# A change to a kernel

A Trainium2 kernel in Tile. Each change is traced through the code before it is run; then its result is given, and at the end why.

## The inputs

From the reference program:

~~~python
D_MODEL = 1024
BATCH = 1
SEQ = 512
DEPTH = 2
N_MIXERS = 2
SSM_GROUP = 16
SSM_GROUPS = D_MODEL // SSM_GROUP
SSM_STATE = 64
CONV_WIDTH = 3
FFN_HIDDEN = ((8 * D_MODEL + 3 * 256 - 1) // (3 * 256)) * 256
N_SSM_LAYERS = (DEPTH + 1) // 2
N_CONV_LAYERS = DEPTH // 2
RMS_EPS = 1e-6
DT_MIN = 1e-3
DT_MAX = 1e-1
kernel_name = "hybrid_s5_shortconv_adaln"
_drawn_inputs = setup_inputs
def setup_inputs(seed: int = 0) -> dict:
    key = jax.random.key(seed)
    ks = jax.random.split(key, 24)
    D, G, P, H, F = D_MODEL, SSM_GROUPS, SSM_STATE, SSM_GROUP, FFN_HIDDEN
    nrm = jax.random.normal
    x = nrm(ks[0], (BATCH, SEQ, D), jnp.float32)
    c = nrm(ks[1], (BATCH, D), jnp.float32)
    norm1_g = 1.0 + 0.02 * nrm(ks[2], (DEPTH, D), jnp.float32)
    norm2_g = 1.0 + 0.02 * nrm(ks[3], (DEPTH, D), jnp.float32)
    w_ada = 0.5 * D ** -0.5 * nrm(ks[4], (DEPTH, D, 6 * D), jnp.float32)
    b_ada = 0.01 * nrm(ks[5], (DEPTH, 6 * D), jnp.float32)
    n_idx = jnp.arange(P, dtype=jnp.float32)
    ssm_a_re = -0.5 + 0.01 * nrm(ks[6], (N_SSM_LAYERS, G, P), jnp.float32)
    ssm_a_im = math.pi * n_idx + 0.01 * nrm(ks[7], (N_SSM_LAYERS, G, P), jnp.float32)
    ssm_log_step = jax.random.uniform(ks[8], (N_SSM_LAYERS, G), jnp.float32,
                                      math.log(DT_MIN), math.log(DT_MAX))
    ssm_b_re = (2 * H) ** -0.5 * nrm(ks[9], (N_SSM_LAYERS, G, P, H), jnp.float32)
    ssm_b_im = (2 * H) ** -0.5 * nrm(ks[10], (N_SSM_LAYERS, G, P, H), jnp.float32)
    ssm_c_re = (2 * P) ** -0.5 * nrm(ks[11], (N_SSM_LAYERS, G, H, P), jnp.float32)
    ssm_c_im = (2 * P) ** -0.5 * nrm(ks[12], (N_SSM_LAYERS, G, H, P), jnp.float32)
    ssm_d = nrm(ks[13], (N_SSM_LAYERS, D), jnp.float32)
    ssm_w_out = D ** -0.5 * nrm(ks[14], (N_SSM_LAYERS, D, 2 * D), jnp.float32)
    conv_w_in = D ** -0.5 * nrm(ks[15], (N_CONV_LAYERS, D, 3 * D), jnp.float32)
    conv_w = CONV_WIDTH ** -0.5 * nrm(ks[16], (N_CONV_LAYERS, CONV_WIDTH, D), jnp.float32)
    conv_w_out = D ** -0.5 * nrm(ks[17], (N_CONV_LAYERS, D, D), jnp.float32)
    w_ffn_in = D ** -0.5 * nrm(ks[18], (DEPTH, D, 2 * F), jnp.float32)
    w_ffn_out = F ** -0.5 * nrm(ks[19], (DEPTH, F, D), jnp.float32)
    final_g = 1.0 + 0.02 * nrm(ks[20], (D,), jnp.float32)
    return {"x": x, "c": c, "norm1_g": norm1_g, "norm2_g": norm2_g,
            "w_ada": w_ada, "b_ada": b_ada,
            "ssm_a_re": ssm_a_re, "ssm_a_im": ssm_a_im, "ssm_log_step": ssm_log_step,
            "ssm_b_re": ssm_b_re, "ssm_b_im": ssm_b_im,
            "ssm_c_re": ssm_c_re, "ssm_c_im": ssm_c_im,
            "ssm_d": ssm_d, "ssm_w_out": ssm_w_out,
            "conv_w_in": conv_w_in, "conv_w": conv_w, "conv_w_out": conv_w_out,
            "w_ffn_in": w_ffn_in, "w_ffn_out": w_ffn_out, "final_g": final_g}
def setup_inputs(seed=0):
    import zlib
    import numpy as np
    out = dict(_drawn_inputs(seed))
    spreads = {}
    factors = {'norm1_g': 4.748,
     'norm2_g': 6.627,
     'b_ada': 3.072,
     'ssm_a_re': 64.0,
     'ssm_a_im': 51.432,
     'ssm_log_step': 58.864,
     'ssm_b_re': 64.0,
     'ssm_b_im': 64.0,
     'ssm_c_re': 64.0,
     'ssm_c_im': 64.0,
     'final_g': 8.783}
    for name, (base, spread) in spreads.items():
        noise = np.random.default_rng([zlib.crc32(name.encode()), seed]).standard_normal(out[name].shape)
        drawn = base * np.exp(spread * noise) if base else spread * noise
        out[name] = __import__('jax').numpy.asarray(drawn.astype(out[name].dtype))
    for name, factor in factors.items():
        out[name] = (out[name] * factor).astype(out[name].dtype)
    return out
~~~

## The kernel

This version passes the check below.

~~~python
import math
from contextlib import ExitStack
import concourse.bass as bass
import concourse.tile as tile
from concourse import mybir
from concourse._compat import with_exitstack
F32 = mybir.dt.float32
F32R = mybir.dt.float32r
I32 = mybir.dt.int32
AF = mybir.ActivationFunctionType
ALU = mybir.AluOpType
AX = mybir.AxisListType
PSUM = bass.MemoryType.PSUM
P = 128
D = 1024
T = 512
TH = T // 2
KD = D // P
F = 2816
FP = F // 256
CH = 8
NC = T // CH
EPS = 1e-6
MAGIC = 12582912.0
LOG2E = 1.4426950408889634
LN2_HI = 0.693359375
LN2_LO = -2.12194440054690583e-4
INV2PI = 0.15915494309189535
TWO_PI = (6.28125, 1.934051513671875e-3, 1.2556659146019570e-6)
PAIRS = D // 256
KB = [(0, 8), (8, 16), (16, 22)]
def f32(ap):
    return ap.bitcast(F32)
class Env:
    pass
def common(tc, ctx):
    nc = tc.nc
    e = Env()
    e.tc, e.nc = tc, nc
    e.V, e.A, e.G, e.PE, e.SP = nc.vector, nc.scalar, nc.gpsimd, nc.tensor, nc.sync
    e.cst = ctx.enter_context(tc.tile_pool(name="cst", bufs=1))
    e.wp = ctx.enter_context(tc.tile_pool(name="wp", bufs=5))
    e.bp = ctx.enter_context(tc.tile_pool(name="bp", bufs=6))
    e.pp = ctx.enter_context(tc.tile_pool(name="pp", bufs=8, space=PSUM))
    def ps(name):
        return e.pp.tile([P, 512], F32, tag="p", name=name)
    def big(name, dt=F32, pool=None):
        return (pool or e.bp).tile([P, 4096], dt, tag="big", name=name)
    def slot(shape, name, dt=F32):
        e.nslot += 1
        return e.wp.tile(shape, dt, tag=("hi", "lo")[e.nslot % 2], name=name)
    e.nslot = 0
    def tt(out, a, b, op, eng=None):
        (eng or e.V).tensor_tensor(out=out, in0=a, in1=b, op=op)
    e.ps, e.big, e.slot, e.tt = ps, big, slot, tt
    e.mul = lambda o, a, b, eng=None: tt(o, a, b, ALU.mult, eng)
    e.add = lambda o, a, b, eng=None: tt(o, a, b, ALU.add, eng)
    e.sub = lambda o, a, b, eng=None: tt(o, a, b, ALU.subtract, eng)
    e.stt = lambda o, a, s, b, op0, op1: e.V.scalar_tensor_tensor(out=o, in0=a, scalar=s, in1=b, op0=op0, op1=op1)
    e.ts = lambda o, a, s1, s2, op0, op1: e.V.tensor_scalar(out=o, in0=a, scalar1=s1, scalar2=s2, op0=op0, op1=op1)
    e.mm = lambda o, l, r, start, stop: e.PE.matmul(out=o, lhsT=l, rhs=r, start=start, stop=stop)
    e.tr = lambda o, i, idn: e.PE.transpose(out=o, in_=i, identity=idn)
    e.cp = lambda o, i: e.A.activation(out=o, in_=i, func=AF.Copy)
    e.vcp = lambda o, i: e.V.tensor_copy(out=o, in_=i)
    e.ident = e.cst.tile([P, P], F32, name="ident")
    e.ones1 = e.cst.tile([P, 2], F32, name="ones1")
    e.xT = e.cst.tile([P, KD, T], F32, name="xT")
    e.cvec = e.cst.tile([P, KD], F32, name="cvec")
    e.vec1 = e.cst.tile([P, 128], F32, name="vec1")
    e.vec2 = e.cst.tile([P, 40], F32, name="vec2")
    e.nst = e.cst.tile([P, 3, 8], F32, name="nst")
    return e
class Weights:
    RAW, BUF, EXTRA = 3, 5, 2
    def __init__(self, e):
        self.wx = None
        self.e, self.src, self.raw, self.t, self.nd, self.np, self.pos = e, [], {}, {}, 0, 0, 0
    def add(self, w, n0, k0, k1):
        self.src.append(w[k0 * P:k1 * P, n0:n0 + 256])
    def dma(self, i):
        while self.nd <= min(i, len(self.src) - 1):
            ap = self.src[self.nd]
            t = self.e.wp.tile([P, ap.shape[0] // P, 256], F32, tag="raw", bufs=self.RAW, name=f"wr{self.nd}")
            self.e.SP.dma_start(out=t, in_=ap.rearrange("(k p) n -> p k n", p=P))
            self.raw[self.nd] = t
            self.nd += 1
    def prep(self, i):
        e = self.e
        while self.np <= min(i, len(self.src) - 1):
            self.dma(self.np)
            r = self.raw.pop(self.np)
            pool = self.wx if self.wx and self.np % (self.BUF + self.EXTRA) < self.EXTRA else e.wp
            hi = pool.tile(list(r.shape), F32R, tag="hi", name=f"wh{self.np}")
            lo = pool.tile(list(r.shape), F32R, tag="lo", name=f"wl{self.np}")
            e.cp(hi, r)
            e.sub(lo, r, f32(hi))
            self.t[self.np] = (hi, lo)
            self.np += 1
            self.dma(self.np + self.RAW - 1)
    def get(self, n):
        self.prep(self.pos + self.BUF + (self.EXTRA if self.wx else 0) - 1)
        r = [self.t.pop(self.pos + i) for i in range(n)]
        self.pos += n
        return r
class Ada:
    def __init__(self, e, order):
        self.e = e
        self.todo = [(i, m, k) for i, m in order for k in range(KD)]
        self.buf, self.fin = None, []
    def step(self, n=1):
        e = self.e
        for _ in range(n):
            if self.fin:
                self.finish()
            if not self.todo:
                return
            i, m, k = self.todo.pop(0)
            if k == 0:
                self.buf = e.big(f"ada{i}{m}").rearrange("p (s n) -> p s n", s=4)
            acc, r = self.buf[:, 0], self.buf[:, 1 + k % 3]
            e.SP.dma_start(out=r, in_=e.w_ada[i, k * P:(k + 1) * P, m * D:(m + 1) * D])
            if k == 0:
                e.V.tensor_scalar_mul(out=acc, in0=r, scalar1=e.cvec[:, 0:1])
            else:
                e.stt(acc, r, e.cvec[:, k:k + 1], acc, ALU.mult, ALU.add)
            if k == KD - 1:
                self.fin.append((i, m, acc))
    def finish(self):
        e = self.e
        while self.fin:
            i, m, acc = self.fin.pop(0)
            ps = e.ps(f"adaps{i}{m}")
            for o in range(KD):
                e.mm(ps[:, o:o + 1], acc[:, o * P:(o + 1) * P], e.ones1[:, 0:1], True, True)
            v, b0 = e.mods[(i, m)], e.VB[(i, m)]
            e.add(v, ps[:, 0:KD], e.vec1[:, b0:b0 + KD])
            if m in (1, 4):
                g0 = e.VN1 if m == 1 else e.VN2[i]
                e.stt(v, v, 1.0, e.vec1[:, g0:g0 + KD], ALU.add, ALU.mult)
def rsqrt_small(e, n, src, scale):
    v, y, t = e.nst[:, 0, 0:n], e.nst[:, 1, 0:n], e.nst[:, 2, 0:n]
    e.ts(v, src, scale, EPS, ALU.mult, ALU.add)
    e.ts(y.bitcast(I32), v.bitcast(I32), -0.5, float(0x5F3759DF), ALU.mult, ALU.add)
    for _ in range(3):
        e.mul(t, y, y)
        e.stt(t, t, -0.5, v, ALU.mult, ALU.mult)
        e.stt(y, t, 1.5, y, ALU.add, ALU.mult)
    return y
@with_exitstack
def hybrid_trunk(ctx: ExitStack, tc, x, c, norm1_g, norm2_g, w_ada, b_ada,
                 ssm_a_re, ssm_a_im, ssm_log_step, ssm_b_re, ssm_b_im, ssm_c_re, ssm_c_im,
                 ssm_d, ssm_w_out, conv_w_in, conv_w, conv_w_out,
                 w_ffn_in, w_ffn_out, final_g, out):
    e = common(tc, ctx)
    nc = tc.nc
    V, A, PE, SP = e.V, e.A, e.PE, e.SP
    e.w_ada = w_ada
    e.args = dict(x=x, c=c, norm1_g=norm1_g, norm2_g=norm2_g, w_ada=w_ada, b_ada=b_ada, a_re=ssm_a_re[0],
                  a_im=ssm_a_im[0], ls=ssm_log_step[0], b=(ssm_b_re[0], ssm_b_im[0]), c_=(ssm_c_re[0], ssm_c_im[0]),
                  d=ssm_d[0], conv_w=conv_w, final_g=final_g)
    e.VB = {(0, 2): 0, (0, 3): 8, (0, 4): 16, (0, 5): 24}
    for m in range(6):
        e.VB[(1, m)] = 32 + 8 * m
    e.VN1, e.VN2, VCW = 80, (88, 96), 104
    e.mods = {k: e.cst.tile([P, KD], F32, name=f"mod{k[0]}{k[1]}") for k in e.VB}
    mods, xT = e.mods, e.xT
    ws = e.ws = Weights(e)
    ada = e.ada = Ada(e, [(0, 4), (0, 3), (0, 5), (1, 1), (1, 0), (1, 2), (1, 4), (1, 3), (1, 5)])
    NH = 2
    wo = ssm_w_out[0]
    for kh in range(2):
        for h in range(2):
            ws.add(wo, h * D, kh * 4, kh * 4 + 4)
    for o in range(1, PAIRS):
        for kh in range(2):
            for h in range(2):
                ws.add(wo, h * D + o * 256, kh * 4, kh * 4 + 4)
    def plan_ffn(i):
        for f in range(FP):
            for kh in range(2):
                for h in range(2):
                    ws.add(w_ffn_in[i], h * F + f * 256, kh * 4, kh * 4 + 4)
            for b, (k0, k1) in enumerate(KB):
                if out_at(b) == f:
                    for o in range(PAIRS):
                        ws.add(w_ffn_out[i], o * 256, k0, k0 + 4)
                        ws.add(w_ffn_out[i], o * 256, k0 + 4, k1)
    def out_at(b):
        return min(KB[b][1] // 2, FP - 1)
    plan_ffn(0)
    for o in range(PAIRS):
        for kh in range(2):
            for s in (1, 2):
                ws.add(conv_w_in[0], s * D + o * 256, kh * 4, kh * 4 + 4)
        for kh in range(2):
            ws.add(conv_w_in[0], o * 256, kh * 4, kh * 4 + 4)
    for o in range(PAIRS):
        for kh in range(2):
            ws.add(conv_w_out[0], o * 256, kh * 4, kh * 4 + 4)
    plan_ffn(1)
    SL = (slice(0, T), slice(0, TH), slice(TH, T))
    def width(s):
        return T if s == 0 else TH
    def acc3(ps, w, kk, n0, r, start, stop):
        wh, wl = w[0][:, kk, n0:n0 + P], w[1][:, kk, n0:n0 + P]
        e.mm(ps, wh, r[0], start, False)
        e.mm(ps, wl, r[0], False, False)
        e.mm(ps, wh, r[1], False, stop)
    def group(units, nk, rhs, s, tiles=None, kouter=False, hook=None, first=True, last=True):
        if tiles is None:
            tiles = [e.ps(f"o{j}") for j in range(2 * len(units))]
        outs = [t[:, 0:width(s)] for t in tiles]
        ks = [(u, kk) for u in range(len(units[0])) for kk in range(units[0][u][0].shape[1])]
        run = lambda j, i: acc3(outs[j], units[j // 2][ks[i][0]], ks[i][1], (j % 2) * P, rhs(i, s),
                                first and i == 0, last and i == len(ks) - 1)
        if kouter:
            for i in range(len(ks)):
                for j in range(len(tiles)):
                    run(j, i)
                if hook:
                    hook(i)
        else:
            for j in range(len(tiles)):
                for i in range(len(ks)):
                    run(j, i)
                if hook:
                    hook(j)
        return tiles
    def getu(npairs, nk, interleaved):
        t = ws.get(npairs * nk)
        if interleaved:
            return [[t[k * npairs + q] for k in range(nk)] for q in range(npairs)]
        return [[t[q * nk + k] for k in range(nk)] for q in range(npairs)]
    with tc.manual_schedule():
        ssm = Ssm(e)
        yT = ssm.run(group, getu)
        fp = ctx.enter_context(tc.tile_pool(name="fp", bufs=2))
        ws.wx = ctx.enter_context(tc.tile_pool(name="wx", bufs=Weights.EXTRA))
        def ft(tag, n=T, dt=F32):
            return fp.tile([P, n], dt, tag=tag, name=tag)
        accs = fp.tile([P, T], F32, tag="acc", bufs=1, name="acc")
        def square(k, s):
            if k == 0:
                A.activation(out=accs[:, SL[s]], in_=xT[:, 0, SL[s]], func=AF.Square)
            else:
                q = ft("sq")[:, 0:width(s)]
                A.activation(out=q, in_=xT[:, k, SL[s]], func=AF.Square)
                e.add(accs[:, SL[s]], accs[:, SL[s]], q)
        def resid(ps, g, k, s):
            e.stt(xT[:, k, SL[s]], ps[:, 0:width(s)], g[:, k:k + 1], xT[:, k, SL[s]], ALU.mult, ALU.add)
        class Norm:
            def __init__(self, s, gs, sh, hi, lo):
                self.s, self.gs, self.sh, self.hi, self.lo = s, gs, sh, hi, lo
            def sums(self):
                self.ps = e.ps("ssq")
                o = (self.s - 1) * TH
                for b in range(2):
                    e.mm(self.ps[:, b:b + 1], accs[:, o + b * P:o + b * P + P], e.ones1[:, 0:1], True, True)
                self.y = rsqrt_small(e, 2, self.ps[:, 0:2], 1.0 / D)
            def spread(self):
                self.r = e.ps("rstd")
                for b in range(2):
                    e.mm(self.r[:, b * P:b * P + P], self.y[:, b:b + 1].to_broadcast([P, P]), e.ident, True, True)
            def apply(self, ks):
                sl = SL[self.s]
                for k in ks:
                    t = ft("nt")[:, 0:TH]
                    e.stt(t, xT[:, k, sl], self.gs[:, k:k + 1], self.r[:, 0:TH], ALU.mult, ALU.mult)
                    A.activation(out=self.hi[:, k, sl], in_=t, func=AF.Identity, bias=self.sh[:, k:k + 1])
                    e.stt(self.lo[:, k, sl], t, self.sh[:, k:k + 1], f32(self.hi[:, k, sl]), ALU.add, ALU.subtract)
        def transition(tail, fix, gs, sh, first):
            hi = e.big("hhi", F32R).rearrange("p (k t) -> p k t", k=KD)
            lo = e.big("hlo", F32R).rearrange("p (k t) -> p k t", k=KD)
            rhs = lambda k, s: (hi[:, k, SL[s]], lo[:, k, SL[s]])
            n1, n2 = Norm(1, gs, sh, hi, lo), Norm(2, gs, sh, hi, lo)
            tiles = tail(1, None)
            for j in range(4):
                fix(j, tiles, 1)
            t2 = [e.ps(f"t2{j}") for j in range(4)]
            def hook(j):
                if j == 0:
                    n1.sums()
                fix(j, t2, 2) if j < 2 else None
                if j == 2:
                    n1.spread()
                    n1.apply([0, 1])
                    fix(2, t2, 2)
                if j == 3:
                    fix(3, t2, 2)
                    n1.apply(range(2, 8))
            tail(2, hook, t2)
            def hook2(i):
                if i == 2:
                    n2.sums()
                if i == 5:
                    n2.spread()
                    n2.apply(range(8))
            first(1, rhs, hook2)
            first(2, rhs, None)
            return hi, lo, rhs
        class Ffn:
            def __init__(self, i):
                self.i, self.hid, self.units = i, {}, None
            def evac(self, f, tiles, s):
                g0, g1, u0, u1 = tiles
                if f not in self.hid:
                    if f % 2 == 0:
                        self.cur = e.big(f"hid{f}", F32R).rearrange("p (f z q t) -> p f z q t", f=2, z=2, q=2)
                    self.hid[f] = self.cur[:, f % 2]
                th, tl = self.hid[f][:, 0], self.hid[f][:, 1]
                for q, (g, u) in enumerate(((g0, u0), (g1, u1))):
                    w = ft("sg")[:, 0:width(s)]
                    A.activation(out=w, in_=g[:, 0:width(s)], func=AF.Silu)
                    e.mul(w, w, u[:, 0:width(s)])
                    e.cp(th[:, q, SL[s]], w)
                    e.sub(tl[:, q, SL[s]], w, f32(th[:, q, SL[s]]))
            def first(self, s, rhs, hook):
                if self.units is None:
                    self.units = getu(2, 2, True)
                tiles = group(self.units, 2, rhs, s, kouter=True, hook=hook)
                self.evac(0, tiles, s)
            def rhs_of(self, b):
                k0 = KB[b][0]
                def rhs(k, s):
                    h = self.hid[(k0 + k) // 2]
                    return h[:, 0, (k0 + k) % 2, SL[s]], h[:, 1, (k0 + k) % 2, SL[s]]
                return rhs
            def fix(self, j, tiles, s, k=None):
                k = 4 + j if k is None else k
                resid(tiles[j], mods[(self.i, 5)], k, s)
                square(k, s)
            def tail(self, s, hook, tiles=None):
                if s == 1:
                    self.tu = getu(2, 2, False)
                return group(self.tu, 2, self.rhs_of(2), s, tiles=tiles, hook=hook)
            def body(self, rhs, steps):
                for f in range(1, FP):
                    tiles = group(getu(2, 2, True), 2, rhs, 0, kouter=True)
                    self.evac(f, tiles, 0)
                    ada.step(steps)
                    for b in range(len(KB)):
                        if out_at(b) == f:
                            self.out(b)
            def out(self, b):
                last = b == len(KB) - 1
                for o in range(2 if last else PAIRS):
                    tiles = group(getu(1, 2, False), 2, self.rhs_of(b), 0)
                    for j in range(2):
                        if last:
                            self.fix(j, tiles, 0, k=2 * o + j)
                        else:
                            resid(tiles[j], mods[(self.i, 5)], 2 * o + j, 0)
        yrhs = lambda k, s: (yT[k // 4][:, 0, k % 4, SL[s]], yT[k // 4][:, 1, k % 4, SL[s]])
        def glu(k, pv, pg, s):
            g = ft("sg")[:, 0:width(s)]
            A.activation(out=g, in_=pg[:, 0:width(s)], func=AF.Sigmoid)
            e.mul(g, g, pv[:, 0:width(s)])
            e.stt(xT[:, k, SL[s]], g, mods[(0, 2)][:, k:k + 1], xT[:, k, SL[s]], ALU.mult, ALU.add)
            square(k, s)
        for o in range(PAIRS - 1):
            if o == 0:
                tiles = ssm.first_tiles(group, getu, yrhs)
            else:
                tiles = group(getu(2, 2, True), 2, yrhs, 0)
            for q in range(2):
                glu(2 * o + q, tiles[q], tiles[2 + q], 0)
            ada.step(6)
        ada.finish()
        st = {}
        def glu_tail(s, hook, tiles=None):
            if s == 1:
                st["u"] = getu(2, 2, True)
            return group(st["u"], 2, yrhs, s, tiles=tiles, hook=hook)
        def glu_fix(j, tiles, s):
            if j >= 2:
                glu(6 + j - 2, tiles[j - 2], tiles[j], s)
        f0 = Ffn(0)
        hi, lo, rhs = transition(glu_tail, glu_fix, mods[(0, 4)], mods[(0, 3)], f0.first)
        f0.body(rhs, 4)
        ada.finish()
        W = lambda t, k: e.vec1[:, VCW + 8 * t + k:VCW + 8 * t + k + 1]
        zs = [None, None]
        def zrhs(k, s):
            z = zs[k // 4]
            return z[:, 0, k % 4, SL[s]], z[:, 1, k % 4, SL[s]]
        cvt = {}
        def conv_cv(k, pc, pv, s):
            if s < 2:
                cvt[k] = fp.tile([P, 10, NC], F32, tag="cv", bufs=2, name="cv")
                V.memset(cvt[k][:, 0:2, 0:1], 0.0)
            cv = cvt[k]
            j0, j1 = ((2, 10), (2, 6), (6, 10))[s]
            g = ft("sg")[:, 0:width(s)]
            e.cp(g, pc[:, 0:width(s)])
            e.mul(cv[:, j0:j1, :], g.rearrange("p (j c) -> p j c", c=NC),
                  pv[:, 0:width(s)].rearrange("p (j c) -> p j c", c=NC))
        def conv_rest(k, pb):
            cv = cvt.pop(k)
            V.tensor_copy(out=cv[:, 0:2, 1:NC], in_=cv[:, 8:10, 0:NC - 1])
            z = ft("nt")
            z3 = z.rearrange("p (j c) -> p j c", c=NC)
            A.activation(out=z3, in_=cv[:, 2:10, :], func=AF.Copy, scale=W(2, k))
            e.stt(z3, cv[:, 1:9, :], W(1, k), z3, ALU.mult, ALU.add)
            e.stt(z3, cv[:, 0:8, :], W(0, k), z3, ALU.mult, ALU.add)
            e.mul(z, z, pb)
            zt = zs[k // 4]
            e.cp(zt[:, 0, k % 4, :], z)
            e.sub(zt[:, 1, k % 4, :], z, f32(zt[:, 0, k % 4, :]))
        def conv_first(s, rhs, hook):
            if s == 1:
                zs[0] = e.big("z0", F32R).rearrange("p (z k t) -> p z k t", z=2, k=4)
                st["u"] = getu(2, 2, True)
            tiles = group(st["u"], 2, rhs, s, kouter=True, hook=hook)
            for q in range(2):
                conv_cv(q, tiles[q], tiles[2 + q], s)
        hi, lo, rhs = transition(f0.tail, f0.fix, mods[(1, 1)], mods[(1, 0)], conv_first)
        for o in range(PAIRS):
            if o:
                if o == 2:
                    zs[1] = e.big("z1", F32R).rearrange("p (z k t) -> p z k t", z=2, k=4)
                tiles = group(getu(2, 2, True), 2, rhs, 0, kouter=True)
                for q in range(2):
                    conv_cv(2 * o + q, tiles[q], tiles[2 + q], 0)
            tb = group(getu(1, 2, False), 2, rhs, 0)
            for q in range(2):
                conv_rest(2 * o + q, tb[q])
            ada.step(4)
        def conv_fix(j, tiles, s, k=None):
            k = 4 + j if k is None else k
            resid(tiles[j], mods[(1, 2)], k, s)
            square(k, s)
        for o in range(2):
            tiles = group(getu(1, 2, False), 2, zrhs, 0)
            for j in range(2):
                conv_fix(j, tiles, 0, 2 * o + j)
            ada.step(4)
        ada.step(99)
        ada.finish()
        def conv_tail(s, hook, tiles=None):
            if s == 1:
                st["u"] = getu(2, 2, False)
            return group(st["u"], 2, zrhs, s, tiles=tiles, hook=hook)
        f1 = Ffn(1)
        hi, lo, rhs = transition(conv_tail, conv_fix, mods[(1, 4)], mods[(1, 3)], f1.first)
        f1.body(rhs, 0)
        ov = out[0].rearrange("(c j) d -> j c d", j=CH)
        xg = {s: e.big(f"xg{s}").rearrange("p (k t) -> p k t", k=KD) for s in (1, 2)}
        def fin_fix(j, tiles, s):
            f1.fix(j, tiles, s)
            fin_scale(4 + j, s)
        def fin_scale(k, s):
            A.activation(out=xg[s][:, k, 0:TH], in_=xT[:, k, SL[s]], func=AF.Copy, scale=e.vec2[:, 8 + k:9 + k])
        def fin_out(n, s):
            for b in range(2):
                yo = e.slot([P, D], "yo")
                for h in range(2):
                    ps = e.ps("yt")
                    for q in range(4):
                        e.tr(ps[:, q * P:(q + 1) * P], xg[s][:, 4 * h + q, b * P:(b + 1) * P], e.ident)
                    if h == 0:
                        A.activation(out=yo[:, 0:512], in_=ps, func=AF.Copy, scale=n.y[:, b:b + 1])
                    else:
                        V.tensor_scalar_mul(out=yo[:, 512:1024], in0=ps, scalar1=n.y[:, b:b + 1])
                j0 = (s - 1) * 4 + 2 * b
                for jj in range(2):
                    (SP if jj == 0 else A).dma_start(out=ov[j0 + jj], in_=yo[jj * NC:(jj + 1) * NC, :])
        n1, n2 = Norm(1, None, None, None, None), Norm(2, None, None, None, None)
        for k in range(4):
            for s in (1, 2):
                fin_scale(k, s)
        tiles = f1.tail(1, None)
        for j in range(4):
            fin_fix(j, tiles, 1)
        t2 = [e.ps(f"t2{j}") for j in range(4)]
        def hook(j):
            if j == 0:
                n1.sums()
            fin_fix(j, t2, 2)
            if j == 2:
                fin_out(n1, 1)
        f1.tail(2, hook, t2)
        n2.sums()
        fin_out(n2, 2)
class Ssm:
    def __init__(self, e):
        self.e = e
    def run(self, group, getu):
        e = self.e
        with e.tc.tile_pool(name="sp", bufs=1) as sp:
            self.sp = sp
            self.loads()
            self.consts()
            self.params()
            self.matrices_in()
            self.rows()
            self.build_v(0)
            self.gemv(0)
            self.build_w1(0)
            self.umod(0)
            self.build_s(0)
            self.build_v(1)
            self.gemv(1)
            self.build_krev(0)
            e.ws.dma(2)
            self.build_w1(1)
            self.umod(1)
            self.build_s(1)
            self.build_krev(1)
            self.gemv_gate()
            self.y_intra(0)
            self.scan(0)
            e.ws.prep(1)
            self.y_inter(0)
            self.y_intra(1)
            self.scan(1)
            e.ws.prep(3)
            self.y_inter(1)
        return self.yT
    def first_tiles(self, group, getu, yrhs):
        return group(getu(2, 2, True), 2, yrhs, 0)
    def loads(self):
        e, sp, a = self.e, self.sp, self.e.args
        V, A, G, SP = e.V, e.A, e.G, e.SP
        self.nat = sp.tile([32, 3, 2, 64], F32, name="nat")
        self.ls = sp.tile([32, 2], F32, name="ls")
        for hf in range(2):
            rows, gr = slice(hf * 16, hf * 16 + 16), slice(hf * 32, hf * 32 + 32)
            for q, n in enumerate(("a_re", "a_im")):
                A.dma_start(out=self.nat[rows, q], in_=a[n][gr].rearrange("(t g) p -> g t p", t=2))
            A.dma_start(out=self.ls[rows, :], in_=a["ls"][gr].rearrange("(t g) -> g t", t=2))
        self.vr1 = sp.tile([P, P], F32, name="vr1")
        self.vr2 = sp.tile([40, P], F32, name="vr2")
        r128 = lambda ap: ap.rearrange("(k p) -> k p", p=P)
        SP.dma_start(out=self.vr2[0:8, :], in_=r128(a["c"][0]))
        bnat = e.big("bnat").rearrange("p (r t q h) -> p r t q h", r=2, t=2, h=16)
        self.bnat = bnat
        for r in range(2):
            for hf in range(2):
                SP.dma_start(out=bnat[hf * 16:hf * 16 + 16, r],
                             in_=a["b"][r][hf * 32:hf * 32 + 32].rearrange("(t g) p h -> g t p h", t=2))
        xtok = e.big("xtok", pool=sp).rearrange("p (f j d) -> p f j d", f=2, j=CH)
        self.xtok = xtok
        xs = a["x"][0].rearrange("(c j) d -> c j d", j=CH)
        for hf in range(2):
            for t in range(2):
                b = hf * 2 + t
                SP.dma_start(out=xtok[t * 64:t * 64 + 64, hf], in_=xs[:, :, b * 256:b * 256 + 256])
        self.cnat = e.slot([P, 1024], "cnat").rearrange("p (r f b q) -> p r f b q", r=2, f=2, b=2)
        for r in range(2):
            for f in range(2):
                for t in range(2):
                    g0 = f * 32 + t * 16
                    A.dma_start(out=self.cnat[:, r, f, :, t * 64:t * 64 + 64],
                                in_=a["c_"][r][g0:g0 + 16].rearrange("(b e) h p -> (e h) b p", e=8))
        self.dn = sp.tile([64, P], F32, name="dn")
        V.memset(self.dn, 0.0)
        A.dma_start(out=self.dn[:, 112:128], in_=a["d"].rearrange("(g h) -> g h", h=16))
        G.memset(e.ident, 0.0)
        G.affine_select(out=e.ident, in_=e.ident, compare_op=ALU.not_equal, fill=1.0, base=0, pattern=[[-1, P]],
                        channel_multiplier=1)
        V.memset(e.ones1, 1.0)
        G.dma_start(out=self.vr2[8:16, :], in_=r128(a["final_g"]))
        G.dma_start(out=self.vr2[16:32, :], in_=r128(a["b_ada"][0, 0:2 * D]))
        G.dma_start(out=self.vr2[32:40, :], in_=r128(a["norm1_g"][0]))
        G.dma_start(out=self.vr1[0:32, :], in_=r128(a["b_ada"][0, 2 * D:]))
        G.dma_start(out=self.vr1[32:80, :], in_=r128(a["b_ada"][1]))
        G.dma_start(out=self.vr1[80:88, :], in_=r128(a["norm1_g"][1]))
        G.dma_start(out=self.vr1[88:104, :], in_=a["norm2_g"].rearrange("i (k p) -> (i k) p", p=P))
        G.dma_start(out=self.vr1[104:128, :], in_=a["conv_w"][0].rearrange("w (k p) -> (w k) p", p=P))
        self.araw = {}
    def aload(self, col, kh):
        e = self.e
        t = e.slot([P, 4, 256], f"aw{col}{kh}")
        e.SP.dma_start(out=t, in_=e.w_ada[0, kh * 512:kh * 512 + 512, col:col + 256].rearrange("(k p) n -> p k n", p=P))
        return t
    def consts(self):
        e, sp, V = self.e, self.sp, self.e.V
        idn = e.ident
        self.mask8 = sp.tile([P, 8], F32, name="mask8")
        self.s16 = sp.tile([P, 16], F32, name="s16")
        self.s64 = sp.tile([P, 64], F32, name="s64")
        self.selh = sp.tile([P, 8, 16], F32, name="selh")
        self.selc = sp.tile([P, 2, 64], F32, name="selc")
        red = lambda o, i: V.tensor_reduce(out=o, in_=i, axis=AX.X, op=ALU.add)
        red(self.mask8, idn.rearrange("p (g h) -> p g h", h=16))
        red(self.s16, idn.rearrange("p (g h) -> p h g", h=16))
        red(self.s64, idn.rearrange("p (t c) -> p c t", t=2))
        e.vcp(self.selh, self.s16.unsqueeze(1).to_broadcast([P, 8, 16]))
        e.vcp(self.selc, self.s64.unsqueeze(1).to_broadcast([P, 2, 64]))
        ps = e.ps("cps")
        e.tr(ps[:, 0:40], self.vr2, idn[0:40, 0:40])
        e.A.activation(out=e.cvec, in_=ps[:, 0:8], func=AF.Silu)
        e.vcp(e.vec2[:, 8:40], ps[:, 8:40])
    def params(self):
        e, sp, V = self.e, self.sp, self.e.V
        mul, add, sub, stt, ts = e.mul, e.add, e.sub, e.stt, e.ts
        nat = self.nat
        e.vcp(nat[:, 2], self.ls.unsqueeze(2).to_broadcast([32, 2, 64]))
        ps = e.ps("aps")
        for q in range(3):
            e.tr(ps[:, q * 32:q * 32 + 32], nat[:, q].rearrange("g t p -> g (t p)"), e.ident[0:32, 0:32])
        scr = sp.tile([P, 21, 32], F32, name="scr")
        (LR, LI, DT, X1, X2, X3, N1, TH_, RR, ZZ, SN, CS, MG, AR, AI, DEN, QR, QI, T1, T2, T3) = (
            scr[:, i, :] for i in range(21))
        it = sp.tile([P, 32], I32, name="it")
        V.tensor_scalar_min(out=LR, in0=ps[:, 0:32], scalar1=-1e-4)
        e.vcp(LI, ps[:, 32:64])
        def expf(out, src):
            ts(X1, src, -88.0, 88.0, ALU.max, ALU.min)
            ts(X3, X1, LOG2E, MAGIC, ALU.mult, ALU.add)
            V.tensor_scalar_sub(out=X3, in0=X3, scalar1=MAGIC)
            stt(X2, X3, -LN2_HI, X1, ALU.mult, ALU.add)
            stt(X2, X3, -LN2_LO, X2, ALU.mult, ALU.add)
            ts(it, X3, 127.0, 8388608.0, ALU.add, ALU.mult)
            co = [1.0 / math.factorial(k) for k in range(8)]
            V.tensor_scalar_mul(out=X1, in0=X2, scalar1=co[7])
            for k in range(6, 0, -1):
                stt(X1, X1, co[k], X2, ALU.add, ALU.mult)
            stt(out, X1, 1.0, it.bitcast(F32), ALU.add, ALU.mult)
        expf(DT, ps[:, 64:96])
        mul(MG, LR, DT)
        mul(TH_, LI, DT)
        ts(N1, TH_, INV2PI, MAGIC, ALU.mult, ALU.add)
        V.tensor_scalar_sub(out=N1, in0=N1, scalar1=MAGIC)
        stt(RR, N1, -TWO_PI[0], TH_, ALU.mult, ALU.add)
        stt(RR, N1, -TWO_PI[1], RR, ALU.mult, ALU.add)
        stt(RR, N1, -TWO_PI[2], RR, ALU.mult, ALU.add)
        V.tensor_scalar_mul(out=RR, in0=RR, scalar1=0.5)
        mul(ZZ, RR, RR)
        sc_ = [(-1.0) ** k / math.factorial(2 * k + 1) for k in range(7)]
        cc_ = [(-1.0) ** k / math.factorial(2 * k) for k in range(8)]
        V.tensor_scalar_mul(out=SN, in0=ZZ, scalar1=sc_[6])
        V.tensor_scalar_mul(out=CS, in0=ZZ, scalar1=cc_[7])
        for k in range(6, 0, -1):
            if k < 6:
                stt(SN, SN, sc_[k], ZZ, ALU.add, ALU.mult)
            stt(CS, CS, cc_[k], ZZ, ALU.add, ALU.mult)
        stt(SN, SN, 1.0, RR, ALU.add, ALU.mult)
        expf(MG, MG)
        stt(AI, CS, 1.0, SN, ALU.add, ALU.mult)
        stt(AI, AI, 2.0, MG, ALU.mult, ALU.mult)
        mul(T1, SN, SN)
        ts(T1, T1, -2.0, 1.0, ALU.mult, ALU.add)
        mul(AR, T1, MG)
        mul(DEN, LR, LR)
        mul(T2, LI, LI)
        add(DEN, DEN, T2)
        V.reciprocal(out=DEN, in_=DEN)
        V.tensor_scalar_sub(out=T1, in0=AR, scalar1=1.0)
        mul(T2, T1, LR)
        mul(T3, AI, LI)
        add(T2, T2, T3)
        mul(QR, T2, DEN)
        mul(T2, AI, LR)
        mul(T3, T1, LI)
        sub(T2, T2, T3)
        mul(QI, T2, DEN)
        self.q = (QR, QI)
        pw = sp.tile([P, 2, 9, 32], F32, name="pw")
        ptmp = sp.tile([P, 2, 4, 32], F32, name="ptmp")
        self.pd = sp.tile([P, 2, 32, 7], F32, name="pd")
        self.pa = sp.tile([P, 2, 32, 8], F32, name="pa")
        e.vcp(pw[:, 0, 1, :], AR)
        e.vcp(pw[:, 1, 1, :], AI)
        def cm(n, k):
            d, s = slice(1 + k, 1 + k + n), slice(1, 1 + n)
            br = pw[:, 0, k:k + 1, :].to_broadcast([P, n, 32])
            bi = pw[:, 1, k:k + 1, :].to_broadcast([P, n, 32])
            t0, t1 = ptmp[:, 0, 0:n, :], ptmp[:, 1, 0:n, :]
            mul(t0, pw[:, 1, s, :], bi)
            mul(t1, pw[:, 1, s, :], br)
            mul(pw[:, 0, d, :], pw[:, 0, s, :], br)
            mul(pw[:, 1, d, :], pw[:, 0, s, :], bi)
            sub(pw[:, 0, d, :], pw[:, 0, d, :], t0)
            add(pw[:, 1, d, :], pw[:, 1, d, :], t1)
        cm(1, 1)
        cm(2, 2)
        cm(4, 4)
        for r in range(2):
            e.vcp(self.pa[:, r].rearrange("p g k -> p k g"), pw[:, r, 1:9, :])
            for k in range(7):
                e.cp(self.pd[:, r, :, k], pw[:, r, 7 - k, :])
        self.co = sp.tile([P, 4, 2, 2, 2, 16], F32, name="co")
        pr, pi = pw[:, 0, 8, :], pw[:, 1, 8, :]
        for lv in range(4):
            h = lambda z: z.rearrange("p (f g) -> p f g", f=2)
            cl = self.co[:, lv].rearrange("p f r s g -> p r s f g")
            e.vcp(cl[:, 0, 0], h(pr))
            V.tensor_scalar_mul(out=cl[:, 0, 1], in0=h(pi), scalar1=-1.0)
            e.vcp(cl[:, 1, 0], h(pi))
            e.vcp(cl[:, 1, 1], h(pr))
            if lv < 3:
                nr, ni = scr[:, 2 * lv, :], scr[:, 2 * lv + 1, :]
                mul(T1, pr, pr)
                mul(T2, pi, pi)
                stt(ni, pr, 2.0, pi, ALU.mult, ALU.mult)
                sub(nr, T1, T2)
                pr, pi = nr, ni
    def matrices_in(self):
        e, sp = self.e, self.sp
        mul, add, sub = e.mul, e.add, e.sub
        idn = e.ident
        bps = [e.ps("bps0"), e.ps("bps1")]
        bn = self.bnat.rearrange("p r t q h -> p r (t q) h")
        for r in range(2):
            for h in range(16):
                e.tr(bps[r][:, h * 32:h * 32 + 32], bn[0:32, r, :, h], idn[0:32, 0:32])
        bt = [b.rearrange("p (h g) -> p g h", g=32) for b in bps]
        bbs = [e.ps("bb0"), e.ps("bb1")]
        self.bb = [b.rearrange("p (g h) -> p g h", h=16) for b in bbs]
        tmp = sp.tile([P, 2, 32, 16], F32, name="bbt")
        qr, qi = (q.unsqueeze(2).to_broadcast([P, 32, 16]) for q in self.q)
        mul(tmp[:, 0], qi, bt[1])
        mul(tmp[:, 1], qi, bt[0])
        mul(self.bb[0], qr, bt[0])
        mul(self.bb[1], qr, bt[1])
        sub(self.bb[0], self.bb[0], tmp[:, 0])
        add(self.bb[1], self.bb[1], tmp[:, 1])
        ct = e.slot([P, 1024], "ct").rearrange("p (r g h) -> p r g h", r=2, h=16)
        self.ct = ct
        for r in range(2):
            ps = e.ps(f"ctp{r}")
            for f in range(2):
                for b in range(2):
                    o = (f * 2 + b) * P
                    e.tr(ps[:, o:o + P], self.cnat[:, r, f, b, :], idn)
            e.A.activation(out=ct[:, r].rearrange("p g h -> p (g h)"), in_=ps, func=AF.Copy,
                           scale=1.0 if r == 0 else -1.0)
        self.w3 = [None, None]
        for hf in range(2):
            self.build_w3(hf)
        ps = e.ps("dps")
        e.tr(ps[:, 0:64], self.dn, idn[0:64, 0:64])
        self.dcol = sp.tile([P, 64], F32, name="dcol")
        e.cp(self.dcol, ps[:, 0:64])
    def build_w3(self, hf):
        e = self.e
        t = e.big(f"w3{hf}").rearrange("p (r g j h) -> p r g j h", r=2, g=16, j=8)
        self.w3[hf] = t
        sh = [P, 8, 8, 16]
        for r in range(2):
            for g0 in range(0, 16, 8):
                gs = slice(hf * 16 + g0, hf * 16 + g0 + 8)
                pr, pi = (self.pa[:, z, gs, :].unsqueeze(3).to_broadcast(sh) for z in range(2))
                m0, m1 = (self.ct[:, z, gs, :].unsqueeze(2).to_broadcast(sh) for z in (r, 1 - r))
                q = self.sp.tile(sh, F32, tag="w3t", bufs=1, name="w3t")
                d = t[:, r, g0:g0 + 8]
                e.mul(q, pi, m1, e.G)
                e.mul(d, pr, m0, e.G)
                (e.add if r == 0 else e.sub)(d, d, q, e.G)
    def rows(self):
        e, sp, A = self.e, self.sp, self.e.A
        xt = self.xtok
        ssq = sp.tile([P, 2, CH], F32, name="ssq")
        s8 = sp.tile([P, CH], F32, name="s8")
        junk = e.slot([P, 256], "junk")
        for hf in range(2):
            for j in range(CH):
                A.activation(out=junk, in_=xt[:, hf, j, :], func=AF.Square, accum_out=ssq[:, hf, j:j + 1])
        e.add(s8, ssq[:, 0], ssq[:, 1])
        ps = e.ps("sps")
        e.mm(ps[:, 0:CH], self.selc.rearrange("p t c -> p (t c)"), s8, True, True)
        rst = rsqrt_small(e, CH, ps[:, 0:CH], 1.0 / D)
        hrow = e.big("hrow").rearrange("p (f g j h) -> p f g j h", f=2, g=16, j=CH)
        u = e.big("u").rearrange("p (f g c) -> p f g c", f=2, c=NC)
        self.u = u
        for hf in range(2):
            for j in range(CH):
                A.activation(out=hrow[:, hf, :, j, :], in_=xt[:, hf, j, :].rearrange("p (g h) -> p g h", h=16),
                             func=AF.Copy, scale=rst[:, j:j + 1])
            for b in range(2):
                pt = [e.ps("up0"), e.ps("up1")]
                for g in range(8):
                    for t in range(2):
                        q = slice(t * 64, t * 64 + 64)
                        e.tr(pt[t][:, g * 64:g * 64 + 64],
                             hrow[q, hf, b * 8 + g].rearrange("p j h -> p (j h)"), e.ident[q, q])
                for t in range(2):
                    g0 = t * 16 + b * 8
                    e.cp(u[:, hf, g0:g0 + 8].rearrange("p g c -> p (g c)"), pt[t])
        for hf in range(2):
            for q in range(2):
                for jq in range(2):
                    ps = e.ps("xtp")
                    for j in range(4):
                        e.tr(ps[:, j * P:j * P + P], xt[:, hf, jq * 4 + j, q * P:q * P + P], e.ident)
                    dst = e.xT[:, hf * 4 + q:hf * 4 + q + 3:2, jq * 256:jq * 256 + 256]
                    e.cp(dst.rearrange("p t (j c) -> p t j c", c=NC), ps.rearrange("p (j t c) -> p t j c", j=4, t=2))
        ps = e.ps("vps")
        e.tr(ps[:, 0:P], self.vr1, e.ident)
        e.vcp(e.vec1, ps[:, 0:P])
        self.v, self.w1, self.w2, self.yp, self.yT = {}, {}, {}, {}, {}
        self.gu = sp.tile([P, 2, 2, 32], F32, name="gu")
        self.sx = e.big("sx").rearrange("p (f c r g) -> p f c r g", f=2, c=NC, r=2)
        e.V.memset(self.sx[:, :, 0], 0.0)
    def build_v(self, hf):
        e = self.e
        t = e.big(f"v{hf}").rearrange("p (r g j h) -> p r g j h", r=2, g=16, j=8)
        self.v[hf] = t
        sh = [P, 4, 7, 16]
        for g0 in range(0, 16, 4):
            gs = slice(hf * 16 + g0, hf * 16 + g0 + 4)
            pr, pi = (self.pd[:, z, gs, :].unsqueeze(3).to_broadcast(sh) for z in range(2))
            for r in range(2):
                m0, m1 = (self.bb[z][:, gs, :].unsqueeze(2).to_broadcast(sh) for z in (r, 1 - r))
                q = e.ps("vq")[:, 0:448].rearrange("p (g j h) -> p g j h", g=4, j=7)
                d = t[:, r, g0:g0 + 4, 0:7, :]
                e.mul(q, pi, m1)
                e.mul(d, pr, m0)
                (e.sub if r == 0 else e.add)(d, d, q)
        for r in range(2):
            e.cp(t[:, r, :, 7, :], self.bb[r][:, hf * 16:hf * 16 + 16, :])
    def build_w1(self, hf):
        e = self.e
        t = e.big(f"w1{hf}", pool=self.sp if hf else None).rearrange("p (g r q) -> p g r q", g=16, r=2)
        self.w1[hf] = t
        for g in range(0, 16, 2):
            ps = e.ps("w1p")
            for b in range(2):
                for r in range(2):
                    o = (2 * b + r) * P
                    e.tr(ps[:, o:o + P], self.v[hf][:, r, g + b].rearrange("p j h -> p (j h)"), e.ident)
            e.cp(t[:, g:g + 2].rearrange("p g r q -> p (g r q)"), ps)
    def gemv(self, hf):
        e = self.e
        ps = e.ps(f"gmv{hf}")
        for m in (1, 0):
            for cb in range(2):
                w = [self.aload(m * D + hf * 512 + cb * 256, kh) for kh in range(2)]
                for q in range(2):
                    o = m * 4 + cb * 2 + q
                    for k in range(KD):
                        e.mm(ps[:, o:o + 1], w[k // 4][:, k % 4, q * P:q * P + P], e.cvec[:, k:k + 1], k == 0, k == KD - 1)
        gm = self.sp.tile([P, 2, 4], F32, tag="gm", bufs=2, name="gm")
        e.add(gm[:, 0], ps[:, 4:8], e.vec2[:, 24 + hf * 4:28 + hf * 4])
        e.add(gm[:, 1], ps[:, 0:4], e.vec2[:, 16 + hf * 4:20 + hf * 4])
        e.stt(gm[:, 0], gm[:, 0], 1.0, e.vec2[:, 32 + hf * 4:36 + hf * 4], ALU.add, ALU.mult)
        gx = self.sp.tile([P, 8, 8], F32, tag="gx", bufs=2, name="gx")
        e.mul(gx, gm.rearrange("p v k -> p (v k)").unsqueeze(2).to_broadcast([P, 8, 8]),
              self.mask8.unsqueeze(1).to_broadcast([P, 8, 8]))
        ps = e.ps("gup")
        e.mm(ps[:, 0:64], self.selh.rearrange("p j h -> p (j h)"), gx.rearrange("p a b -> p (a b)"), True, True)
        e.vcp(self.gu[:, hf].rearrange("p v g -> p (v g)"), ps[:, 0:64])
    def gemv_gate(self):
        e = self.e
        ps = e.ps("gmvg")
        for cb in range(4):
            w = [self.aload(2 * D + cb * 256, kh) for kh in range(2)]
            for q in range(2):
                o = cb * 2 + q
                for k in range(KD):
                    e.mm(ps[:, o:o + 1], w[k // 4][:, k % 4, q * P:q * P + P], e.cvec[:, k:k + 1], k == 0, k == KD - 1)
        e.add(e.mods[(0, 2)], ps[:, 0:KD], e.vec1[:, 0:KD])
    def umod(self, hf):
        e, u, gu = self.e, self.u, self.gu
        for g in range(32):
            s, b = gu[:, hf, 0, g:g + 1], gu[:, hf, 1, g:g + 1]
            if g % 2 == 0:
                e.A.activation(out=u[:, hf, g, :], in_=u[:, hf, g, :], func=AF.Identity, scale=s, bias=b)
            else:
                e.ts(u[:, hf, g, :], u[:, hf, g, :], s, b, ALU.mult, ALU.add)
    def build_s(self, hf):
        e, t = self.e, self.sx[:, hf]
        for b in range(4):
            ps = e.ps("sps")
            for i in range(4):
                gp = b * 4 + i
                for r in range(2):
                    for tq in range(2):
                        o = (r * 4 + i) * 64
                        e.mm(ps[tq * 64:tq * 64 + 64, o:o + 64], self.w1[hf][:, gp, r, tq * 64:tq * 64 + 64],
                             self.u[:, hf, tq * 16 + gp, :], True, True)
            src = ps.rearrange("p (r i c) -> p c r i", r=2, i=4)
            e.cp(t[:, 1:, :, b * 4:b * 4 + 4], src[:, 0:NC - 1])
    def build_krev(self, hf):
        e = self.e
        kr = e.slot([P, 32, 16], "krev")
        pst = [e.ps("krp0"), e.ps("krp1")]
        for gp in range(16):
            for r in range(2):
                for t in range(2):
                    q = slice(t * 64, t * 64 + 64)
                    e.mm(pst[t][:, gp * 16:gp * 16 + 16], self.v[hf][q, r, gp].rearrange("p j h -> p (j h)"),
                         self.ct[q, r, hf * 16 + gp], r == 0, r == 1)
        e.mul(kr, self.dcol[:, hf * 32:hf * 32 + 32].unsqueeze(2).to_broadcast([P, 32, 16]),
              e.ident[:, 112:128].unsqueeze(1).to_broadcast([P, 32, 16]))
        for t in range(2):
            e.add(kr[:, t * 16:t * 16 + 16], kr[:, t * 16:t * 16 + 16],
                  pst[t][:, 0:256].rearrange("p (g h) -> p g h", h=16))
        w = e.big(f"w2{hf}").rearrange("p (j g h) -> p j g h", j=CH, h=16)
        self.w2[hf] = w
        e.G.memset(w, 0.0)
        for j in range(CH):
            n = 16 * (j + 1)
            e.A.dma_start(out=w[0:n, j], in_=kr[P - n:P])
    def y_intra(self, hf):
        e = self.e
        self.yp[hf] = []
        for b in range(4):
            ps = e.ps("yps")
            self.yp[hf].append(ps)
            for i in range(4):
                for t in range(2):
                    g = t * 16 + b * 4 + i
                    e.mm(ps[t * 64:t * 64 + 64, i * P:i * P + P], self.u[:, hf, g, :], self.w2[hf][:, :, g, :],
                         i == 0, False)
    def scan(self, hf):
        e = self.e
        X = self.sx[:, hf]
        cp = e.ps("scc")
        cf = cp[:, 0:256].rearrange("p (l r s g) -> p l r (s g)", l=4, r=2, s=2)
        e.vcp(cf, self.co[:, :, hf].rearrange("p l r s g -> p l r (s g)"))
        def step(src, dst, n, lv):
            for a in range(0, n, 8):
                b = min(n, a + 8)
                m = b - a
                q = e.ps("scq")[:, 0:64 * m].rearrange("p (n r x) -> p n r x", n=m, r=2)
                e.mul(q, src[:, a:b].rearrange("p n r g -> p n (r g)").unsqueeze(2).to_broadcast([P, m, 2, 32]),
                      cf[:, lv].unsqueeze(1).to_broadcast([P, m, 2, 32]))
                q2 = q.rearrange("p n r (s g) -> p n r s g", s=2)
                for s in range(2):
                    e.add(dst[:, a:b], dst[:, a:b], q2[:, :, :, s, :])
        for lv in range(3):
            s = 1 << lv
            n = (NC - 1) // (2 * s)
            step(X[:, s:2 * s * n:2 * s], X[:, 2 * s:2 * s * n + 1:2 * s], n, lv)
        for i in range(8, NC - 8, 8):
            step(X[:, i:i + 1], X[:, i + 8:i + 9], 1, 3)
        for lv in (2, 1, 0):
            s = 1 << lv
            n = NC // (2 * s) - 1
            step(X[:, 2 * s:2 * s * n + 1:2 * s], X[:, 3 * s:2 * s * n + s + 1:2 * s], n, lv)
    def y_inter(self, hf):
        e = self.e
        y2 = e.big(f"yT{hf}", F32R).rearrange("p (z k t) -> p z k t", z=2, k=4)
        self.yT[hf] = y2
        yts = []
        for b in range(4):
            ps = self.yp[hf][b]
            for i in range(4):
                gp = b * 4 + i
                for r in range(2):
                    for t in range(2):
                        q = slice(t * 64, t * 64 + 64)
                        e.mm(ps[q, i * P:i * P + P], self.sx[q, hf, :, r, gp],
                             self.w3[hf][q, r, gp].rearrange("p j h -> p (j h)"), False, i == 3 and r == 1)
            if b % 2 == 0:
                yts.append(e.slot([P, CH, 8, 16], "yt"))
            e.A.activation(out=yts[-1][:, :, b % 2 * 4:b % 2 * 4 + 4, :].rearrange("p j g h -> p g j h"),
                           in_=ps.rearrange("p (g j h) -> p g j h", g=4, j=CH), func=AF.Gelu_apprx_tanh)
        for b in range(2):
            for jq in range(2):
                ps = e.ps("ytp")
                for j in range(4):
                    e.tr(ps[:, j * P:j * P + P], yts[b][:, jq * 4 + j].rearrange("p g h -> p (g h)"), e.ident)
                pv = ps.rearrange("p (j t c) -> p t j c", j=4, t=2)
                dst = [y2[:, z, b:b + 3:2, jq * 256:jq * 256 + 256].rearrange("p t (j c) -> p t j c", c=NC)
                       for z in range(2)]
                e.cp(dst[0], pv)
                e.sub(dst[1], pv, f32(dst[0]))
_INS = ["x", "c", "norm1_g", "norm2_g", "w_ada", "b_ada", "ssm_a_re", "ssm_a_im", "ssm_log_step",
        "ssm_b_re", "ssm_b_im", "ssm_c_re", "ssm_c_im", "ssm_d", "ssm_w_out", "conv_w_in", "conv_w",
        "conv_w_out", "w_ffn_in", "w_ffn_out", "final_g"]
_OUTS = [((1, 512, 1024), "float32")]
def kernel(**inputs):
    import numpy as _np
    import concourse.bacc as _bacc
    import concourse.tile as _tile
    from concourse import mybir as _mybir
    from concourse.bass_utils import run_bass_kernel_spmd as _run
    nc = _bacc.Bacc("TRN2", target_bir_lowering=False, num_devices=1)
    arrays, args = {}, []
    for name in _INS:
        a = _np.ascontiguousarray(inputs[name])
        arrays[f"in_{name}_dram"] = a
        args.append(nc.dram_tensor(f"in_{name}_dram", a.shape, _mybir.dt.from_np(a.dtype), kind="ExternalInput").ap())
    for i, (shape, dtype) in enumerate(_OUTS):
        dt = _mybir.dt.from_np(_np.dtype(dtype))
        args.append(nc.dram_tensor(f"out_{i}_dram", shape, dt, kind="ExternalOutput").ap())
    with _tile.TileContext(nc) as tc:
        hybrid_trunk(tc, *args)
    r = _run(nc, [arrays], core_ids=[0])
    got = tuple(r.results[0][f"out_{i}_dram"] for i in range(len(_OUTS)))
    return got[0]
~~~

## The check

Each version is built for the chip and then run in the instruction-level simulator with its race detector on. The run must end, and the outputs must be finite and agree with the reference within bounds. A version can fail by a data race, a semaphore race, a deadlock, NaN or inf, wrong values, a read of memory that it has not written, or a refusal by the build. The simulator fills memory that was never written with NaN and refuses most reads of bytes that still belong to an earlier tile. Tile gives a tile its slot at its first write; tiles of one tag take their slots in the order in which the code first writes them, while other ready work may be reordered; a deadlock over slots is found when the kernel is built.

## Change 1, to the kernel above

~~~diff
--- before.py
+++ after.py
@@ -109,9 +109,8 @@
         self.buf, self.fin = None, []
     def step(self, n=1):
         e = self.e
+        self.finish()
         for _ in range(n):
-            if self.fin:
-                self.finish()
             if not self.todo:
                 return
             i, m, k = self.todo.pop(0)
~~~

### Trace

1. The diff has one hunk, in `Ada.step`. `self.finish()` now runs once at entry, and the per-trip `if self.fin: self.finish()` is removed. It touches the `fin` list, the `"p"` PSUM tile `adaps`, `e.mods`, and the lifetime of the `"big"` tiles in `bp` (bufs=6). No shape, index or semaphore line changes.

2. Is finishing on an empty list legal? `while self.fin:` falls through, so an empty call emits nothing. That closes it.

3. Are all modulation vectors still written before use? `todo` has 9*8 = 72 entries, with completions at 8, 16, 24 and so on. The GLU loop makes 3 calls of 6. Call one covers 1-6. Call two covers 7-12, completing ada(0,4) at 8 and opening the next tile at 9. Call three finishes the first, covers 13-18, completes (0,3) at 16 and opens (0,5) at 17. The `ada.finish()` after the loop consumes (0,3), so `mods[(0, 4)]` and `mods[(0, 3)]` exist before the transition. Values are not the problem here.

4. Can a pending `acc` be overwritten? The new trip takes a fresh `e.big(...)`, and `r` is a slice of that new tile. The pending tile still has a later reader in `finish`, so it keeps its slot. The effect is one extra live `big` tile from a completion in mid-call to the next call.

5. Slots in the GLU loop: `yT0`, `yT1`, the pending ada tile and the new one make 4 of 6. Nothing blocks there.

6. `f0.body(rhs, 4)` starts at count 18. `hhi` and `hlo` are read by every group up to f=10. `hid0` and `hid2` (each holding two f) are read by `out(0)`, since `KB[0]` is (0, 8) and `out_at(0)` is 4.
 f=1: 19-22, live hhi, hlo, hid0, (0,5) = 4.
 f=2: hid2 is opened, giving 5. The call covers 23-26: (0,5) completes at 24 and (1,1) opens at 25. Live: hhi, hlo, hid0, hid2, (0,5) pending, (1,1) = 6. Exactly full.
 f=3: entry finishes (0,5), then 27-30. Live 5.

7. f=4: `evac` opens hid4: hhi, hlo, hid0, hid2, hid4, (1,1) = 6. The call covers 31-34. Entry finds `fin` empty. Count 32 completes (1,1) and appends it. Count 33 has k == 0 and opens the tile for (1,0), the fifth ada tile. Before the change, `finish` stood between 32 and 33, so the matmuls reading (1,1) could release its slot. Now those matmuls are emitted only in the f=5 call. A seventh slot is needed.

8. Could another of the six be released first? hhi and hlo are needed by the f=5 group. hid4 is needed by `out(1)` at f=8. (1,1) waits for f=5. Only hid0 and hid2 remain, with last readers in `self.out(b)`, written after `ada.step(steps)`. All four `o` groups of `out(0)` read both tiles.

9. Can `out(0)` run while the new tile waits? Its first write is the SP DMA `e.SP.dma_start(out=r, ...)`. Vector's `tensor_scalar_mul(out=acc, in0=r, ...)` waits on it, and code order under `tc.manual_schedule()` puts this ahead of Vector's part of `out(0)`. The f=4 `get(4)` at position p prepares through p+6, because `BUF + EXTRA - 1` is 6. `out(0)` o=0 uses p+4 and p+5; o=1 uses p+6 and p+7. Unit p+7 needs `e.sub(lo, r, f32(hi))` on Vector, behind the blocked multiply. VectorE's queue is strict FIFO, as the Trainium skill's TensorE page says. So PE stops at o=1, hid0 and hid2 stay held, and the DMA never gets its slot: SP, Vector and PE form a cycle.

10. Correction to the reach of step 9: the body of `manual_schedule` is not printed, so keeping code order is inferred from its name. A scheduler free to hoist `out(0)` above the ada trip could escape.

11. Other places: f=6 opens at 41 with hhi, hlo, hid4, hid6 and two ada tiles = 6, which fits. At f=8 count 48 completes and 49 opens with hhi, hlo, hid4, hid6, hid8 and two ada tiles = 7, the same pattern with `out(1)` after the call. In the conv part the entries run out at 72, and the later calls finish the last vector.

12. Weighing: no wrong value or stale read appears, since each vector is finished before its reader. The first fault met is the seventh `big` tile at f=4, count 33, with every slot held by a tile whose last reader is written later. The forecast is a deadlock over slots, found when the kernel is built.

Verdict before the run: it deadlocks (chance of passing: 5 in 100).

### Result

The version deadlocked.

~~~text
DeadlockException: Deadlock detected!
Tile ada10_3485 (needed by I-3486, InstDMACopy from kernel.py::120) is waiting for a slot of tag 'big' of pool 'bp' (bufs=6); all of that tag's slots are held by ada11_3189, hhi_2311, hid0_2787, hid2_3174, hid4_3470, hlo_2312.
If the tiles on a line above must be live at the same time, raise bufs= for their tag or give some of them another tag.
  line 979, in kernel: with _tile.TileContext(nc) as tc:
~~~

## Why change 1 failed

Another version passed the same check. Against the failing version:

~~~diff
--- before.py
+++ after.py
@@ -124,6 +124,7 @@
                 e.stt(acc, r, e.cvec[:, k:k + 1], acc, ALU.mult, ALU.add)
             if k == KD - 1:
                 self.fin.append((i, m, acc))
+                return
     def finish(self):
         e = self.e
         while self.fin:
@@ -363,7 +364,7 @@
                 tiles = group(getu(2, 2, True), 2, yrhs, 0)
             for q in range(2):
                 glu(2 * o + q, tiles[q], tiles[2 + q], 0)
-            ada.step(6)
+            ada.step(8)
         ada.finish()
         st = {}
         def glu_tail(s, hook, tiles=None):
@@ -433,7 +434,8 @@
             for j in range(2):
                 conv_fix(j, tiles, 0, 2 * o + j)
             ada.step(4)
-        ada.step(99)
+        while ada.todo:
+            ada.step(8)
         ada.finish()
         def conv_tail(s, hook, tiles=None):
             if s == 1:
~~~

`Ada.step` now calls `self.finish()` only once, at entry, so a vector completed in mid-call keeps its `big` tile until the next call. The GLU loop consumes 18 entries. `f0.body(rhs, 4)` then takes 19-22, 23-26, 27-30 and, at f=4, 31-34. Entry 32 appends `ada11`; entry 33 has `k == 0` and asks for `ada10`. At that point `hhi`, `hlo`, `hid0`, `hid2`, `hid4` and `ada11` hold all six slots, exactly the message's list.

The matmuls that read `ada11` are written only at the f=5 entry. The readers of `hid0` and `hid2` in `self.out(b)` come after `ada.step(steps)`. So each release is written behind the request. The deciding rule is in the message: a tile waits for a slot of its tag, and live tiles hold them all. In the starting kernel `if self.fin: self.finish()` inside the loop stood between 32 and 33.

In the repair, `return` after the append ends the call at a completed vector, so the next tile is opened only after the entry `finish()`. `ada.step(8)` makes the GLU loop consume 24, so steps of 4 end exactly on multiples of 8. By count at f=4 either alone keeps the live tiles at six (not run apart). The `return` alone would not do for the values, though: with calls of 6 the GLU loop would take entries 1-6, 7-8 and 9-14, so vector (0,3), complete only at 16, would be missing when the transition reads `mods[(0, 3)]`. `ada.step(8)` also prevents that.

On a chip. The build stops while the instructions are being ordered, so no program exists and nothing reaches a chip.

The trace in hindsight. The forecast was right. Steps 7 and 8 decided it: a seventh `big` tile at f=4, entry 33, with the same six holders that the message names. Step 9 gives the cycle in detail through unit p+7; the message confirms the blocked DMA and the holders but not that chain. Step 10 rested on the unprinted body of `manual_schedule`; the result settles that no reordering escaped the cycle. Step 11 named a second place, entry 49 at f=8 with seven tiles. That was not run, since the build stops earlier. The passing version lacks it: there f=8 covers 53-56, the next vector opens at 57 after `finish()`, and six tiles are live.

To carry over. When a change moves a tile's last reader from inside a loop to the next call, count the live tiles of that tag at every new request in between, and check that some holder's last reader is written before that request.
